# A change to a kernel

A Trainium2 kernel in raw Bass. Each change is traced through the code before it is run; then its result is given, and at the end why.

## The inputs

From the reference program:

~~~python
D_MODEL = 1024
BATCH = 1
SEQ = 256
DEPTH = 2
N_A_LAYERS = DEPTH // 2
N_B_LAYERS = DEPTH - N_A_LAYERS
CONV_WIDTH = 31
FOX_HEADS = 16
FOX_HEAD_DIM = D_MODEL // FOX_HEADS
MEM_LEN = 256
MEM_HEADS = 4
MEM_HEAD_DIM = D_MODEL // MEM_HEADS
D_FF = 4 * D_MODEL
Q_BLOCK = 128
RMS_EPS = 1e-6
LN_EPS = 1e-5
DEPTH_2 = 1
GLA_HEADS = 4
GLA_DK = D_MODEL // 16
GLA_DV = D_MODEL // 8
GLA_LOWRANK = 16
GLA_TAU = 16.0
GLA_CHUNK = 64
MOBA_HEADS = 4
MOBA_DH = 128
MOBA_BLOCK = 256
MOBA_TOPK = 3
MOBA_QCHUNK = 32
NUM_BUCKETS = 32
MAX_DISTANCE = 128
MAX_EXACT = NUM_BUCKETS // 2
D_FF_2 = 2816
FFN_RES = 0.5
EPS = 1e-6
N_MOD = 9
GLA_QK_W = GLA_HEADS * GLA_DK
GLA_V_W = GLA_HEADS * GLA_DV
MOBA_W = MOBA_HEADS * MOBA_DH
IN_SIZES = (GLA_QK_W, GLA_QK_W, GLA_V_W, GLA_LOWRANK, GLA_V_W, MOBA_W, MOBA_W, MOBA_W, D_MODEL, D_MODEL)
IN_WIDTH = sum(IN_SIZES)
_drawn_inputs = setup_inputs
def setup_inputs(seed=0):
    out = dict(first_inputs(seed))
    for name, value in second_inputs(seed + 1).items():
        if name != "x":
            out[name + "_2"] = value
    return out
def setup_inputs(seed=0):
    import zlib
    import numpy as np
    out = dict(_drawn_inputs(seed))
    spreads = {}
    factors = {'norm_mix_g': 2.958,
     'norm_mem_g': 8.0,
     'norm_memsrc_g': 8.0,
     'conv_pw1_b': 7.222,
     'conv_dw_b': 3.766,
     'conv_ln_g': 2.925,
     'conv_ln_b': 8.0,
     'kv_norm_g': 5.936,
     'b_ada_2': 6.522,
     'norm_ff1_2': 7.2,
     'norm_mix_2': 4.668,
     'b_gla_lr_2': 8.0,
     'gla_norm_2': 8.0,
     'rel_bias_2': 4.323,
     'norm_ff2_2': 7.532}
    for name, (base, spread) in spreads.items():
        noise = np.random.default_rng([zlib.crc32(name.encode()), seed]).standard_normal(out[name].shape)
        drawn = base * np.exp(spread * noise) if base else spread * noise
        out[name] = __import__('jax').numpy.asarray(drawn.astype(out[name].dtype))
    for name, factor in factors.items():
        out[name] = (out[name] * factor).astype(out[name].dtype)
    return out
~~~

## The kernel

This version passes the check below. Parts that the changes do not touch are left out, as marked.

~~~python
from contextlib import ExitStack
import numpy as np
import concourse.bass as bass
from concourse import mybir
F32 = mybir.dt.float32
F32R = mybir.dt.float32r
BF16 = mybir.dt.bfloat16
ACT = mybir.ActivationFunctionType
ALU = mybir.AluOpType
AX = mybir.AxisListType
P = 128
D = 1024
T = 256
KT = D // P
PAIRS = KT // 2
# ... lines 16 to 27 left out
RING = 4
# ... lines 29 to 31 left out
SEGMENT = KT
# ... lines 33 to 38 left out
EARLY = [("gu1", "ffa", 2), ("gu2", "ffb", 2)]
EARLY_NORMS = [norm for _, norm, _ in EARLY]
COLUMNS = [
    ("mix0", KT), ("mix1", KT), ("memq0", KT), ("memq1", KT), ("src0", KT), ("src1", KT),
    ("ff0", KT), ("ff1", KT), ("pw1_b", 2 * KT), ("dw_b", KT), ("ln_g", KT), ("ln_b", KT),
    ("pw2_b", KT), ("kv", KT), ("final1", KT), ("ffa", KT), ("mixn", KT), ("ffb", KT),
# ... lines 45 to 53 left out
class Stage:
    def __init__(self, name, kind, chunks, elems, per_acc=1):
        self.name, self.kind, self.chunks, self.elems, self.per_acc = name, kind, chunks, elems, per_acc
        self.accs = chunks // per_acc
        self.native = name in NATIVE
def plan():
    full = KT * 256
    seq = [
# ... lines 62 to 70 left out
        Stage("up1", "cols", 16, full), Stage("down1", "deep32", 16, full, 4),
        Stage("gu1", "cols", KF2, full), Stage("dn1", "deep22", 16, 11 * P, 4),
        Stage("incol0", "cols", 1, full), Stage("inlr", "rows16", 1, KT * 16), Stage("incols", "cols", 7, full),
        Stage("inrows", "rows", 4, full),
        Stage("ingates", "cols", 8, full), Stage("branch", "branch", 8, KT * P), Stage("out", "cols", 4, full),
        Stage("gu2", "cols", KF2, full), Stage("dn2", "deep22", 16, 11 * P, 4),
    ]
    ring = acc = low = 0
    early = {name: chunks for name, _, chunks in EARLY}
# ... lines 80 to 90 left out
RESIDUALS = ["pw2", "memo0", "down0", "foxo", "memo1", "down1", "dn1", "out", "dn2"]
# ... lines 92 to 109 left out
def ring_of(n):
    s = next(s for s in PLAN if not s.native and s.base <= n < s.base + s.chunks)
    return s.ring + n - s.base
NORMS = [("mix0", 0), ("mem", 0), ("memq0", 1), ("ff0", 1), ("fox", 2), ("memq1", 1),
         ("ff1", 1), ("ffa", 2), ("mixn", 1), ("ffb", 2), ("final2", 0)]
DEFERRED = {"memq0": "memq0", "up0": "ff0", "memq1": "memq1", "up1": "ff1"}
TILED_NORMS = ["memq0", "ff0", "fox", "ff1", "ffa", "mixn", "ffb", "final2"]
TILED_OPERANDS = ["memq0", "ff0", "ff1"] + EARLY_NORMS
FOLLOWS = {"pw2": "memq0", "memo0": "ff0", "down0": "fox", "foxo": "memq1", "memo1": "ff1", "down1": "ffa",
           "dn1": "mixn", "out": "ffb", "dn2": "final2"}
FOLDED = ["fox", "ffa", "mixn", "ffb", "final2"]
# ... lines 121 to 124 left out
def stat_count(q):
    return sum(1 if n in ("mix0", "mem") else 2 if n in FOLDED else PAIRS for n, _ in NORMS[:q])
LN_TABLE = 3
BESIDE_PW1 = [13, 12, 11, 11, 11, 2, 12, 0]
LN_MEAN, LN_SQUARES = 3, 6
BESIDE_SQUARES = {"fox": 5, "ffa": 0, "mixn": 3, "ffb": 0, "final2": 5}
SINGLE = ["fox", "mixn"]
ATTENTIONS = [("mem0", MEM_HEADS, MEM_HEADS), ("fox", HEADS, HEADS // 2), ("mem1", MEM_HEADS, MEM_HEADS),
# ... lines 133 to 140 stand in the diff
def elems_of(n):
    return next(s.elems for s in PLAN if not s.native and s.base <= n < s.base + s.chunks)
def x_ready(name, p):
    if name in RESIDUALS:
        return [("acc_summed", STAGE[name].acc_base + p + 1)]
    return [("x_normed", p + 1)]
def hidden_kind(name):
    return name.rstrip("012")
def hidden_base(name):
    return {"up1": STAGE["up0"].chunks, "gu2": STAGE["gu1"].chunks}.get(name, 0)
# ... lines 151 to 153 left out
def norm_index(name):
    return [n for n, _ in NORMS].index(name)
def norm_base(name):
    return PAIRS * sum(k for _, k in NORMS[:norm_index(name)])
# ... lines 158 to 170 left out
def program(nc, dram, out):
    ctx = ExitStack()
    with ctx:
# ... lines 174 to 188 left out
        hA = place("hA", [P, KT, 2 * T], F32R)
# ... lines 190 to 261 left out
        hU = phased("hU", [P, KT, 2 * T], 44, F32R)
# ... lines 263 to 311 left out
        LEVEL_SLOTS = [("incols", c) for c in range(3, 7)] + [("inrows", c) for c in range(4)] + [("ingates", 0)]
# ... lines 313 to 321 left out
        def _(sp):
# ... lines 323 to 327 left out
            def load(st, c, known):
                slot = (st.base + known) % RING
                n = st.ring + known - RING
                if n >= 0:
                    prev = next(s for s in PLAN if s.ring <= n < s.ring + s.chunks)
# ... lines 333 to 358 left out
            ada_after = {STAGE[name].ring + c + BEHIND: m + 1 for (name, c), m in ADA_TILE.items()}
            ada_after[STAGE[ADA_SLOTS[0][0]].ring] = 0
            for st in PLAN:
                numbers = range(st.ring, st.ring + st.chunks)
                if any(n in ada_after for n in numbers):
# ... lines 364 to 375 left out
        def _(pe):
# ... lines 377 to 417 left out
            def split_values():
                st = STAGE["memv1"]
                for c in range(st.chunks):
                    weights_ready(st, c)
                    pe.wait_ge(S("memory_kept"), 3 * (KT // 2) + c - 1)
                    for kt in range(KT):
# ... lines 424 to 426 left out
                        for tt in range(TT):
                            dst = acc[:, c % 2, tt, 0:T]
                            hi, lo = (hA[:, kt, i * T + tt * P:i * T + (tt + 1) * P] for i in range(2))
                            nc.tensor.matmul(dst, hi, w, start=kt == 0, stop=False, skip_group_check=True)
                            nc.tensor.matmul(dst, hi, lo_w, start=False, stop=False, skip_group_check=True)
                            mm = nc.tensor.matmul(dst, lo, w, start=False, stop=kt == KT - 1, skip_group_check=True)
# ... lines 433 to 470 left out
                        mm = nc.tensor.matmul(dst, lo_w, h[:, kt, 0, :], start=False, stop=kt == KT - 1,
                                              skip_group_check=True)
                if p == PAIRS - 1:
                    mm.then_inc(S("chunk_done"), 1)
            def early_linear(name, norm, e, u):
# ... lines 476 to 485 stand in the diff
                st = STAGE[name]
                h = h if callable(h) else tile_of(h)
                slot = (st.base + c) % RING
                if p == 0:
                    weights_ready(st, c)
# ... lines 491 to 507 left out
            def linear(name, h, ready, after=None, steps=False, parts=False, begun=(), begun_at=None):
                st = STAGE[name]
                h = h if callable(h) else tile_of(h)
                def body(c, known, half=None, pair=None, span=None):
# ... lines 512 to 518 left out
                    if st.per_acc == 1:
                        a, known_a, q = c, known, 0
                    else:
                        q = known % st.per_acc
                        a, known_a = None, known // st.per_acc
# ... lines 524 to 526 left out
                    if st.per_acc == 1 and begins:
                        acc_free(st, a, known_a)
                    elif st.per_acc > 1 and q == 0:
                        acc_free(st, known_a, known_a)
                    w = wsplit[:, slot, :, :]
                    tilewise = name in TILEWISE and known // st.per_acc == LAST
# ... lines 533 to 572 left out
                    if ends:
                        mm.then_inc(S("chunk_done"), 1)
                        if after and (st.per_acc > 1 or known < RING or st.chunks < 3 * RING):
# ... lines 576 to 597 left out
                if steps:
# ... lines 599 to 604 left out
                if st.per_acc > 1:
# ... lines 606 to 612 left out
            def pair_ready(base):
                ready = {2 * p: [(S("norm_lo"), base + p + 1)] for p in range(PAIRS)}
                for i, name in enumerate(TILED_OPERANDS):
                    if base == norm_base(name):
                        ready[KT - 2], ready[KT - 1] = [(S("tile_lo"), i + 1)], [(S("norm_lo"), base + PAIRS)]
                for i, name in enumerate(SINGLE):
                    if base == norm_base(name):
                        ready[0], ready[1] = [(S("first_lo"), i + 1)], [(S("norm_lo"), base + 1)]
                return ready
            def norm_sums(name, pairs=range(PAIRS), filler=0):
                q = norm_index(name)
                first = LAST - 1 if name in FOLDED else 0
                for p in pairs:
# ... lines 626 to 635 left out
                    if name == "ffa" and p == first:
                        pe.wait_ge(S("gain_sq"), 2)
                    for j in range(2):
# ... lines 639 to 647 left out
                        if name == "ffa":
# ... lines 649 to 655 left out
            def keep_clock(n):
                pe.wait_ge(S("ident_bf"), 1)
                for _ in range(n):
                    nc.tensor.matmul(turned[:, 0, :], ident_bf[:], mask_bf[:], start=True, stop=True)
            sums_left = {}
            def residual(name, h, ready, norm, parts=(), begun=()):
                per = STAGE[name].per_acc
                lag = 2 if per == 1 else 1
                early = []
                def after(c):
                    if norm in FOLDED and per > 1:
                        if c == LAST * per + 1:
                            early.extend(range(LAST))
                            norm_sums(norm, early)
                    elif (c + 1 - lag) % per == 0 and c + 1 > lag:
                        early.append((c + 1 - lag) // per - 1)
                        norm_sums(norm, early[-1:])
# ... lines 673 to 676 left out
                if norm in DEFERRED.values():
                    return
                if norm in EARLY_NORMS:
                    sums_left[norm] = range(len(early), PAIRS)
                    return
                norm_sums(norm, range(len(early), PAIRS - 1))
                norm_sums(norm, [LAST], filler=BESIDE_SQUARES[norm])
                if norm != "final2":
                    keep_clock(40)
            def attention(name, q, k, v, prob, probT, extra, dh, ready, leads=(), between={}, values_ready={}):
                _, n_heads, n_groups = next(a for a in ATTENTIONS if a[0] == name)
# ... lines 688 to 757 left out
            def memory_attention(layer, hl, q, k, v, prob, probT, kept, dest):
                st = STAGE[f"memq{layer}"]
                out_part = linear(f"memo{layer}", dest, memory_tiles(layer), parts=True)
                begin, chunk = linear(st.name, hl, pair_ready(norm_base(st.name)), steps=True)
# ... lines 762 to 766 left out
            for _ in range(34):
# ... lines 768 to 808 left out
            memory_attention(0, hA, mq0, mk0, lambda kt, at, n: mv0[:, kt, at:at + n], prob0, probT0,
                             (S("memory_kept"), 2 * KT), hM)
            residual("memo0", hM, memory_tiles(0), "ff0", begun=MEMORY_OPEN.values())
            linear("up0", hA, pair_ready(norm_base("ff0")))
            residual("down0", hid, {2 * c: [(S("up_lo"), c + 1)] for c in range(KF // 2)}, "fox")
            nb = norm_base("fox")
            def fox_chunk(name):
                ready = pair_ready(nb) if name == "k0" else pair_ready(nb + PAIRS) if name == "q0" else None
                return linear(f"fox{name}", hB if name[0] == "q" else hA, ready, steps=True)[1]
            _, fox_gates = linear("foxf", hA, None, steps=True)
# ... lines 819 to 900 left out
            memory_attention(1, hA, mq1, mk1, lambda kt, at, n: mv1[:, at // T, kt, at % T:at % T + n], prob1, probT1,
                             (S("memory_back"), 32), hB)
            residual("memo1", hB, memory_tiles(1), "ff1", begun=MEMORY_OPEN.values())
            linear("up1", hA, pair_ready(norm_base("ff1")))
            residual("down1", hid, {2 * c: [(S("up_lo"), hidden_base("up1") + c + 1)] for c in range(KF // 2)}, "ffa")
            early_linear("gu1", "ffa", eA, hU)
            residual("dn1", hid, {c: [(S("gu_lo"), c + 1)] for c in range(KF2)}, "mixn")
            _, in_col = linear("incol0", hA, pair_ready(norm_base("mixn")), steps=True)
            _, in_lr = linear("inlr", hA, None, steps=True)
# ... lines 910 to 965 left out
            def behind_incols(c):
# ... lines 967 to 977 left out
                else:
                    behind_mixing("incols")(c)
            def behind_mixing(stage):
                def after(c):
# ... lines 982 to 990 left out
                    elif stage == "ingates" and c == VALUES_AT:
                        gla_values()
                    elif stage == "ingates" and c == SUMS_AT:
                        gla_sums()
                return after
            _, in_chunk = linear("incols", hA, None, after=behind_incols, steps=True)
# ... lines 997 to 999 left out
            for c in range(1, STAGE["incols"].chunks):
                in_chunk(c, c)
            linear("inrows", hA, None, after=behind_mixing("inrows"))
            _, gate_chunk = linear("ingates", hA, None, after=behind_mixing("ingates"), steps=True)
# ... lines 1004 to 1027 left out
        def _(act):
            def wait(sem, value):
                act.wait_ge(S(sem), value)
# ... lines 1031 to 1038 left out
            def low(st, a, known_a, width=T):
                par = (st.acc_base + known_a) % 2
                wait("chunk_done", a * st.per_acc + (st.base + st.per_acc))
# ... lines 1042 to 1045 left out
            def linear(name, post=None, flush=None, width=T, steps=False, late=False, split=True):
                st = STAGE[name]
                def body(c, known):
                    if st.per_acc == 1:
                        if name not in RESIDUALS + WHOLE and not early_chunk(name, known):
                            low(st, c, known, width)
                        if post:
                            post(c, known)
                    elif known % st.per_acc == 0 and post:
                        post(known // st.per_acc, known // st.per_acc)
                    if st.base + known + RING < N_CHUNKS and split and not (late and known == st.chunks - 1):
                        split_hi(st, c + RING, known + RING)
                if steps:
                    return body
                if st.per_acc == 1 and name != "pw1":
                    groups(act, st.chunks, body, lead=RING, tail=RING)
                else:
                    for c in range(st.chunks):
                        body(c, c)
                if flush:
                    flush()
# ... lines 1067 to 1089 left out
            def norm_root(name):
# ... lines 1091 to 1093 left out
                if name == "ffa":
# ... lines 1095 to 1097 left out
            def norm_hi(name, dest, which=0, shift=None, pairs=range(PAIRS)):
                nb = norm_base(name) + PAIRS * which
# ... lines 1100 to 1120 left out
            def norm(name, src, ready, dests, shift=None):
# ... lines 1122 to 1126 left out
            def residual(name, norm_name, dests, shift=None):
# ... lines 1128 to 1130 left out
                early = norm_name in EARLY_NORMS
                deferred = norm_name in DEFERRED.values() or early
                def last_hi(j):
                    kt = 2 * LAST + j
                    if j == 0:
                        wait("tile_h", TILED_OPERANDS.index(norm_name) + 1)
                    else:
                        wait("norm_h", norm_base(norm_name) + PAIRS)
                    nc.scalar.activation(half_of(dests[0], 0, kt, 1), tsum[:, LAST % 2, j:j + 1, :],
                                         ACT.Copy).then_inc(S("norm_hi" if j else "tile_hi"), 1)
                def last_tiles():
                    q = norm_index(norm_name)
                    for j in range(2 if deferred and not early else 0):
                        last_hi(j)
                    for j in range(2):
# ... lines 1146 to 1151 left out
                        if j == 0 and norm_name in FOLDED:
                            wait("squares_folded", fold_count(norm_name, 2))
                        elif j == 0:
                            wait("norm_stat", stat_count(q) + LAST - 1)
                        nc.scalar.activation(aux[:, square_at(norm_name, LAST), j, :], x[:, kt, :],
# ... lines 1157 to 1159 left out
                def pair_done(p):
# ... lines 1161 to 1163 left out
                    norm_squares(norm_name, x, ready, [p])
                    if deferred:
                        norm_hi(norm_name, dests[0], pairs=[p])
                def flush():
                    if not deferred or early:
                        log_table(norm_name)
                    pair_done(PAIRS - 1)
                def post(a, ka):
                    if ka >= 1:
                        pair_done(a - 1)
                    if ka == PAIRS - 1 and deferred and not early:
                        log_table(norm_name)
                if early:
                    at = EARLY_NORMS.index(norm_name)
                    nc.scalar.activation(dests[0][:, :, 0, 0:2], twice(mod[:, shift:shift + KT]), ACT.Copy).then_inc(S("early_shift"), 1)
                linear(name, late=True, flush=flush, post=post)
                norm_root(norm_name)
                if st.base + st.chunks - 1 + RING < N_CHUNKS:
                    split_hi(st, st.chunks - 1 + RING, st.chunks - 1 + RING)
                if norm_name == "ffa":
                    wait("norm_var", norm_index("ffa") + 1)
                    inverse_root("out1_root", 0, stat[:, 0, :], aux[:, 0, 1, :], 1 / D, col("rms_eps"))
                if early:
                    norm_hi(norm_name, dests[1], 1, shift)
# ... lines 1188 to 1190 left out
                for i, dest in enumerate(dests):
                    norm_hi(norm_name, dest, i, shift)
# ... lines 1193 to 1203 left out
            def feed_forward(up):
                hi = hidden_hi(up, hid)
                n = STAGE[up].chunks
                linear(up, post=lambda c, known: hi(c - 1, known - 1) if known >= 1 else None,
                       flush=lambda: hi(n - 1, n - 1))
            def gated_feed_forward(gu):
                hi = hidden_hi(gu, hid)
                n = STAGE[gu].chunks
                def post(c, known):
                    if known >= 1:
                        hi(c - 1, known - 1)
                    par = (STAGE[gu].acc_base + known) % 2
                    wait("acc_summed", c + (STAGE[gu].acc_base + 1))
                    nc.scalar.activation(aux[:, par, 0, :], gated_tile(gu, known, par), ACT.Sigmoid,
                                         bias=early_s[:, known, 0:1] if early_chunk(gu, known) else 0.0).then_inc(S("gu_sig"), 1)
                linear(gu, post=post, flush=lambda: hi(n - 1, n - 1))
            def attention(name, scale, prob, probT, dest, leads=(), between={}):
                _, n_heads, n_groups = next(a for a in ATTENTIONS if a[0] == name)
# ... lines 1222 to 1259 left out
            def memory_attention(layer, prob, probT, dest):
                chunk = linear(f"memq{layer}", steps=True)
# ... lines 1262 to 1321 left out
            def spill_out(which):
                def after(c):
# ... lines 1324 to 1326 left out
                    beside[which, c]()
# ... lines 1328 to 1367 left out
            beside = {
# ... lines 1369 to 1380 left out
            for p in range(PAIRS):
                nc.scalar.activation(hA[:, 2 * p:2 * p + 2, 0:T], mem_h[1][:, 2 * p:2 * p + 2, :],
# ... lines 1383 to 1387 left out
            residual("pw2", "memq0", [hA])
            memory_attention(0, prob0, probT0, hM)
            residual("memo0", "ff0", [hA])
            feed_forward("up0")
            residual("down0", "fox", [hA])
# ... lines 1393 to 1396 left out
            linear("foxk0", split=False)
            linear("foxf", width=HEADS, split=False)
# ... lines 1399 to 1401 left out
            linear("foxv0", split=False)
# ... lines 1403 to 1446 left out
            residual("foxo", "memq1", [hA])
            memory_attention(1, prob1, probT1, hB)
            residual("memo1", "ff1", [hA])
# ... lines 1450 to 1453 left out
            residual("down1", "ffa", [eA, hU], shift=0)
            gated_feed_forward("gu1")
            residual("dn1", "mixn", [hA], shift=3 * KT)
            s = STAGE["dn1"]
# ... lines 1458 to 1468 left out
            def behind_incols(c, known):
                if c == 1:
                    log_sigmoid(loga[:], za[:], zl[:], "lr_z", 1)
                    wait("acc_summed", STAGE["incols"].acc_base + 1)
# ... lines 1473 to 1477 left out
                else:
                    behind_mixing("incols")(c, known)
            def behind_mixing(stage):
                def post(c, known):
# ... lines 1482 to 1487 left out
                    elif stage == "ingates" and c == VALUES_AT:
# ... lines 1489 to 1495 left out
                    elif stage == "ingates" and c == ROOT_AT:
# ... lines 1497 to 1501 left out
            linear("incols", post=behind_incols)
            linear("inrows", post=behind_mixing("inrows"))
            gate_chunk = linear("ingates", post=behind_mixing("ingates"), steps=True)
# ... lines 1505 to 1509 left out
            attention("moba", float(P) ** -0.5, prob2, probT2,
                      lambda at, n: mo[:, at:at + 1, 0:T] if at < 2 else hA[:, 4 + at:5 + at, 0:T],
# ... lines 1512 to 1515 left out
            def branch(c, known):
                wait("acc_summed", STAGE["ingates"].acc_base + c + 1)
# ... lines 1518 to 1521 left out
            linear("branch", post=branch, flush=lambda: hi(KT - 1, KT - 1), late=True)
            split_hi(st, st.chunks - 1 + RING, st.chunks - 1 + RING)
            residual("out", "ffb", [eB, hA], shift=6 * KT)
            gated_feed_forward("gu2")
            residual("dn2", "final2", [])
        @block.vector
        def _(dve):
            V = nc.vector
            def wait(sem, value):
                dve.wait_ge(S(sem), value)
            AHEAD = RING - 1
            def split_lo(st, c, known):
                n = st.base + known
                slot = n % RING
                wait("w_hi", c + (st.base + 1))
                e = elems_of(n)
                V.tensor_tensor(wsplit[:, slot, 1, 0:e], raw[:, slot, 0:e], wsplit[:, slot, 0, 0:e].bitcast(F32),
                                ALU.subtract).then_inc(S("w_lo"), 1)
            def total(st, a, known_a, dest=None, width=T):
                par = (st.acc_base + known_a) % 2
                wait("acc_low", a + (st.low_base + 1))
                dst = tsum[:, par, :, :] if dest is None else dest
                if st.name in DEFERRED:
                    t = tsum[:, par, :, :]
                    V.tensor_tensor(t, acc[:, par, :, 0:width], lowp[:, :, 0:width], ALU.add).then_inc(S("unscaled"), 1)
                    wait("unscaled", a + (scaled_base(st.name) + 1))
                    V.tensor_tensor(dst, t, spread(rstd[:], 2), ALU.mult).then_inc(S("acc_summed"), 1)
# ... lines 1549 to 1555 stand in the diff
                        before(c, known)
# ... lines 1557 to 1564 stand in the diff
                        if urgent and known == st.chunks - 1:
                            urgent()
                    elif evict and early_chunk(name, known):
                        evict(known)
                    elif last:
                        if known == 0 and name in DEFERRED:
                            wait("norm_lo", norm_base(DEFERRED[name]) + PAIRS)
                        if dest is None or name in DEFERRED:
                            done = st.base + known + AHEAD
                            wait("w_lo", N_CHUNKS if done >= N_CHUNKS else c + (st.base + AHEAD))
                        total(st, a, ka, dest(a) if dest else None, width)
                    if last and early and not combine:
                        early(a, ka)
                    if ahead:
                        split_lo(st, c + AHEAD, known + AHEAD)
                    if (name, known) in ADA_TILE:
                        ada_tile(ADA_TILE[name, known])
                    if last and post:
                        post(a, ka)
                if steps:
                    return body
                if st.per_acc == 1 and not straight:
                    groups(dve, st.chunks, body, lead=RING, tail=RING)
                else:
                    for c in range(st.chunks):
                        body(c, c)
                if flush:
                    flush()
            def operand_h(norm_name, p, src, gain):
                if p >= 2:
                    wait("norm_lo", norm_base(norm_name) + p - 1)
# ... lines 1596 to 1599 left out
            def operand_lo(norm_name, p, dest):
                wait("norm_hi", norm_base(norm_name) + p + 1)
                V.tensor_tensor(half_of(dest, 1, 2 * p, 2), tsum[:, p % 2, :, :],
                                half_of(dest, 0, 2 * p, 2).bitcast(F32), ALU.subtract).then_inc(S("norm_lo"), 1)
            def add_to_x(name, gain=None, bias=None, operand=None):
# ... lines 1605 to 1617 left out
                def last_tile(a, ka, j, scalars):
# ... lines 1619 to 1622 left out
                    elif st.per_acc == 1:
                        wait("half_done", [n for n in TILEWISE if STAGE[n].per_acc == 1].index(name) + 1)
                    else:
                        wait("chunk_done", st.base + st.chunks - st.per_acc // 2)
# ... lines 1627 to 1631 left out
                    done.then_inc(S("acc_summed" if j else "x_tile"), 1)
                    if operand:
                        i = TILED_OPERANDS.index(operand[0])
                        if j == 0:
                            wait("norm_lo", norm_base(operand[0]) + LAST - 1)
# ... lines 1637 to 1642 left out
                        for low in range(2 * j):
                            if low == 0:
                                wait("tile_hi", i + 1)
                            else:
                                wait("norm_hi", norm_base(operand[0]) + PAIRS)
                            V.tensor_tensor(half_of(dest, 1, 2 * a + low, 1), tsum[:, a % 2, low:low + 1, :],
                                            half_of(dest, 0, 2 * a + low, 1).bitcast(F32),
                                            ALU.subtract).then_inc(S("norm_lo" if low else "tile_lo"), 1)
                def combine(a, ka):
                    first = bias or gain
                    if a != LAST or name not in TILEWISE:
                        wait("chunk_done", (a + 1) * st.per_acc + st.base)
                    if a == LAST and name in TILEWISE:
                        if operand:
                            wait("norm_lo", norm_base(operand[0]) + LAST - 1)
                        for j in range(1 if st.per_acc > 1 else 0, 2):
# ... lines 1659 to 1669 left out
                norm_name = FOLLOWS[name]
# ... lines 1671 to 1684 left out
                def before(c, known):
                    if operand and known >= 1 and known % st.per_acc == 0:
                        operand_lo(operand[0], known // st.per_acc - 1, operand[1])
                    if norm_name in FOLDED and known in (2 * st.per_acc, 3 * st.per_acc):
                        p = known // st.per_acc - 1
                        wait("norm_sq", PAIRS * norm_index(norm_name) + p + 1)
                        if p == 2:
                            wait("squares_folded", fold_count(norm_name, 1))
                        if norm_name == "ffa":
                            weigh(p)
                        V.tensor_tensor(aux[:, 1, :, :], aux[:, 1, :, :], aux[:, 0, :, :],
                                        ALU.add).then_inc(S("squares_folded"), 1)
                    if st.per_acc > 1 and known == st.chunks - 2:
                        last_tile(LAST, LAST, 0, bias or gain)
                if norm_name in EARLY_NORMS:
                    i = EARLY_NORMS.index(norm_name)
                    first = operand[1]
# ... lines 1702 to 1712 stand in the diff
                V.tensor_tensor(tmp, tmp, v, ALU.mult).then_inc(S(sem), 1)
                wait(sem, n + 2)
                V.scalar_tensor_tensor(out=r, in0=tmp, scalar=1.5, in1=r, op0=ALU.add, op1=ALU.mult).then_inc(S(sem), 1)
                wait(sem, n + 3)
            def norm_scale(name):
                q = norm_index(name)
                wait("norm_root", 2 * q + 1)
                if name == "ffa":
# ... lines 1721 to 1727 left out
            def norm_apply(name, src, dest, gain, which=0, shift=None, pairs=range(PAIRS), beside={}):
                nb = norm_base(name) + PAIRS * which
                single = which == 0 and name in SINGLE
                def lo_tile(kt):
                    t, hi = tsum[:, kt // 2 % 2, kt % 2, :], dest[:, kt, 0:T].bitcast(F32)
                    if shift is None:
                        return V.tensor_tensor(dest[:, kt, T:2 * T], t, hi, ALU.subtract)
                    return V.scalar_tensor_tensor(out=dest[:, kt, T:2 * T], in0=t,
                                                  scalar=mod[:, shift + kt:shift + kt + 1], in1=hi,
                                                  op0=ALU.add, op1=ALU.subtract)
                def lo(p):
                    if p == 0 and single:
                        wait("first_hi", SINGLE.index(name) + 1)
                        lo_tile(0).then_inc(S("first_lo"), 1)
                        wait("norm_hi", nb + 1)
                        lo_tile(1).then_inc(S("norm_lo"), 1)
                        return
                    wait("norm_hi", nb + p + 1)
                    if shift is None:
                        last = V.tensor_tensor(dest[:, 2 * p:2 * p + 2, T:2 * T], tsum[:, p % 2, :, :],
                                               dest[:, 2 * p:2 * p + 2, 0:T].bitcast(F32), ALU.subtract)
                    else:
                        for j in range(2):
                            last = lo_tile(2 * p + j)
                    last.then_inc(S("norm_lo"), 1)
                for p in pairs:
                    if which or p >= 2:
                        wait("norm_lo", nb + p - 1)
                    for j in range(2):
                        kt = 2 * p + j
                        last = V.scalar_tensor_tensor(out=tsum[:, p % 2, j, :], in0=src[:, kt, :], scalar=gain(kt),
                                                      in1=rstd[:], op0=ALU.mult, op1=ALU.mult)
                        if p == 0 and j == 0 and single:
                            last.then_inc(S("first_h"), 1)
                    last.then_inc(S("norm_h"), 1)
                    if p == 0 and single:
                        lo(0)
                    elif p >= (2 if single else 1):
                        lo(p - 1)
                    if p in beside:
                        beside[p]()
                if PAIRS - 1 in pairs:
                    lo(PAIRS - 1)
            def norm(name, src, dests, shift=None):
                norm_scale(name)
                for i, (dest, gain) in enumerate(dests):
                    norm_apply(name, src, dest, gain, i, shift)
# ... lines 1775 to 1783 left out
            def lo_of(name, dest, pair):
                def lo(c, known):
                    wait(f"{hidden_kind(name)}_hi", c + (hidden_base(name) + 1))
                    par = (STAGE[name].acc_base + known) % 2
                    if pair:
                        d = hid[:].rearrange("p (c j) t -> p c j t", j=2)[:, c, :, :]
                        V.tensor_tensor(d[:, :, T:2 * T], tsum[:, par, :, :], d[:, :, 0:T].bitcast(F32),
                                        ALU.subtract).then_inc(S(f"{hidden_kind(name)}_lo"), 1)
                    else:
                        V.tensor_tensor(dest[:, c, T:2 * T], gated_tile(name, known, par), dest[:, c, 0:T].bitcast(F32),
                                        ALU.subtract).then_inc(S(f"{hidden_kind(name)}_lo"), 1)
                return lo
            def feed_forward(up, down, operand=None):
                st = STAGE[up]
                lo = lo_of(up, hid, True)
# ... lines 1799 to 1801 left out
                    wait("acc_summed", c + (st.acc_base + 1))
                    V.scalar_tensor_tensor(out=t, in0=t, scalar=0.0, in1=t, op0=ALU.max, op1=ALU.mult).then_inc(S("up_r"), 1)
                linear(up, early=lambda c, known: lo(c - 1, known - 1) if known >= 1 else None, post=square,
                       flush=lambda: lo(st.chunks - 1, st.chunks - 1))
                add_to_x(down, operand=operand)
            def early_evict(name, c):
# ... lines 1808 to 1813 stand in the diff
            def gated_feed_forward(gu, dn, gain, ahead=None, beside={}, operand=None):
                st = STAGE[gu]
                lo = lo_of(gu, hid, False)
                def gated(c, known):
                    par = (st.acc_base + known) % 2
                    t0, t1 = tsum[:, par, 0, :], tsum[:, par, 1, :]
                    wait("gu_sig", c + (hidden_base(gu) + 1))
                    if early_chunk(gu, known):
                        if known == 0:
                            t0, t1 = early_t[:, 0, :], early_t[:, 1, :]
                        wait("early_shift_kept", 2 * [g for g, _, _ in EARLY].index(gu) + known + 1)
                        V.scalar_tensor_tensor(out=t0, in0=t0, scalar=early_s[:, known, 0:1], in1=aux[:, par, 0, :],
                                               op0=ALU.add, op1=ALU.mult).then_inc(S("gu_p"), 1)
                        wait("gu_p", c + (hidden_base(gu) + 1))
                        V.scalar_tensor_tensor(out=t0, in0=t1, scalar=early_s[:, known, 1:2], in1=t0,
                                               op0=ALU.add, op1=ALU.mult).then_inc(S("gu_r"), 1)
                        return
                    V.tensor_tensor(t0, t0, t1, ALU.mult).then_inc(S("gu_p"), 1)
                    wait("gu_p", c + (hidden_base(gu) + 1))
                    V.tensor_tensor(t0, t0, aux[:, par, 0, :], ALU.mult).then_inc(S("gu_r"), 1)
# ... lines 1834 to 1841 stand in the diff
                    ahead()
                add_to_x(dn, gain, operand=operand)
            def plain(name, t, steps=False):
                return linear(name, dest=lambda a: t[:].rearrange("p (c j) t -> p c j t", j=2)[:, a, :, :],
                              steps=steps)
            def rows(name, t, steps=False):
                return linear(name, dest=lambda a: t[:].rearrange("p r (c n) -> p r c n", n=T)[:, :, a, :],
                              steps=steps)
            def attention(name, scale, prob, dest, leads=(), between={}):
                _, n_heads, n_groups = next(a for a in ATTENTIONS if a[0] == name)
# ... lines 1852 to 1890 left out
            def memory_attention(layer, queries, prob, dest):
                chunk = plain(f"memq{layer}", queries, steps=True)
# ... lines 1893 to 1987 left out
            for p in range(PAIRS):
                wait("mem_hi", p + 1)
                V.tensor_tensor(hA[:, 2 * p:2 * p + 2, T:2 * T], mem_h[1][:, 2 * p:2 * p + 2, :],
                                hA[:, 2 * p:2 * p + 2, 0:T].bitcast(F32), ALU.subtract).then_inc(S("mem_lo"), 1)
# ... lines 1992 to 1996 left out
            split_lo(STAGE["memv1"], 0, 0)
# ... lines 1998 to 2014 left out
            split_lo(STAGE["memv1"], 1, 1)
# ... lines 2016 to 2018 left out
            split_lo(STAGE["memv1"], 2, 2)
            ln_product(2)
            ln_lo(1)
            split_lo(STAGE["memv1"], 3, 3)
# ... lines 2023 to 2025 left out
            for c in range(STAGE["pw2"].chunks):
                split_lo(STAGE["pw2"], c, c)
            add_to_x("pw2", bias=lambda kt: col("pw2_b", kt), operand=("memq0", hA, lambda kt: col("memq0", kt)))
# ... lines 2029 to 2032 left out
            add_to_x("memo0", operand=("ff0", hA, lambda kt: col("ff0", kt)))
            feed_forward("up0", "down0")
            norm("fox", x, [(hA, lambda kt: col("kv", kt))])
            def fox_queries(pairs):
                norm_apply("fox", x, hB, lambda kt: col("mix1", kt), 1, pairs=pairs)
            def fox_chunk(name, split=True):
                g = int(name[1])
                dest = fv[:, :, g * T:(g + 1) * T] if name[0] == "v" else (fk if name[0] == "k" else fq)[:, 2 * g:2 * g + 2, :]
                linear(f"fox{name}", dest=lambda a: dest, split=split)
# ... lines 2042 to 2046 left out
            fox_chunk("k0", split=False)
            linear("foxf", dest=lambda a: small[:, 0, :].rearrange("p (r n) -> p r n", r=TT), width=HEADS, split=False)
# ... lines 2049 to 2055 left out
            split_lo(STAGE["foxk0"], AHEAD, AHEAD)
            fox_chunk("v0", split=False)
# ... lines 2058 to 2068 left out
            for name in ("foxf", "foxv0"):
                split_lo(STAGE[name], AHEAD, AHEAD)
# ... lines 2071 to 2086 left out
            def fox_split(name):
                split_lo(STAGE[name], AHEAD, AHEAD)
                if (name, 0) in ADA_TILE:
                    ada_tile(ADA_TILE[name, 0])
# ... lines 2091 to 2096 left out
            for s in range(FOX_PAIRS):
# ... lines 2098 to 2109 left out
                if s == FOX_PAIRS - 2:
                    split_lo(STAGE["foxo"], 3, 3)
# ... lines 2112 to 2114 left out
            add_to_x("foxo", operand=("memq1", hA, lambda kt: col("memq1", kt)))
            memory_attention(1, mq1, prob1, hB)
            add_to_x("memo1", operand=("ff1", hA, lambda kt: col("ff1", kt)))
            def modulation_parts(parts):
                wait("ada_step", 2 * SEGMENT * (max(seg for seg, _ in parts) + 1))
                for seg, gain in parts:
                    m = mod[:, SEGMENT * seg:SEGMENT * (seg + 1)]
# ... lines 2122 to 2125 left out
                        V.tensor_scalar(m, m, 0.5, None, ALU.mult).then_inc(S("mod_used"), 1)
            def modulated(seg):
                return lambda kt: mod[:, SEGMENT * seg + kt:SEGMENT * seg + kt + 1]
            modulation_parts([(1, "ffa")])
            wait("mod_used", 1)
            V.tensor_tensor(mod[:, SEGMENT:2 * SEGMENT], mod[:, SEGMENT:2 * SEGMENT], col("final1", 0, KT),
# ... lines 2132 to 2138 stand in the diff
                wait("out1_var", 1)
                wait("out1_root", 2)
                newton("out1_rstd", 0, aux[:, 1, 1, :], aux[:, 0, 1, :], var[:])
            def final1_pair(p):
                for kt in (2 * p, 2 * p + 1):
                    last = V.scalar_tensor_tensor(out=x[:, kt, :], in0=x[:, kt, :], scalar=col("final1", kt),
# ... lines 2145 to 2151 left out
            gated_feed_forward("gu1", "dn1", modulated(2), beside=final1,
                               ahead=first_gains)
            norm("mixn", x, [(hA, modulated(4))], shift=3 * SEGMENT)
# ... lines 2155 to 2162 left out
            def behind_incols(c, known):
# ... lines 2164 to 2174 left out
                else:
                    behind_mixing("incols")(c, known)
# ... lines 2177 to 2206 left out
            linear("incols", dest=lambda a: inT[:, IN_TILE[a + 1]:IN_TILE[a + 1] + 2, :], before=turned_lr,
                   post=behind_incols, straight=True)
            linear("inrows", dest=lambda a: inV[:].rearrange("p r (c n) -> p r c n", n=T)[:, :, a, :],
                   post=behind_mixing("inrows"), straight=True)
            gate_chunk = linear("ingates", dest=lambda a: gates[:, a, :, :], before=gla_variance,
                                post=behind_mixing("ingates"), steps=True)
# ... lines 2213 to 2229 left out
            def moba_out(part, at, n):
                hl = mo[:, at:at + 1, :] if at < 2 else hA[:, 4 + at:5 + at, :]
# ... lines 2232 to 2236 left out
            lo = lo_of("branch", hM, False)
            st = STAGE["branch"]
            for c in range(KT):
# ... lines 2240 to 2245 left out
                V.tensor_tensor(t, acc[:, par, :, 0:T], gates[:, c, :, :], ALU.mult).then_inc(S("acc_summed"), 1)
                wait("acc_summed", st.acc_base + c + 1)
                V.tensor_tensor(t[:, 0, :], t[:, 0, :], t[:, 1, :], ALU.add).then_inc(S("branch_r"), 1)
                if c >= 1:
                    lo(c - 1, c - 1)
                if c < KT - 2:
                    split_lo(st, c + AHEAD, c + AHEAD)
            lo(KT - 1, KT - 1)
            for c in (KT - 2, KT - 1):
                split_lo(st, c + AHEAD, c + AHEAD)
# ... lines 2256 to 2262 stand in the diff
            gated_feed_forward("gu2", "dn2", modulated(8), ahead=last_gain)
            q = norm_index("final2")
            for p in range(PAIRS):
                wait("norm_sq", PAIRS * q + p + 1)
                for kt in (2 * p, 2 * p + 1):
                    last = V.tensor_scalar(x[:, kt, :], x[:, kt, :], col("final2", kt), None, ALU.mult)
# ... lines 2269 to 2275 left out
        def _(pool):
            G = nc.gpsimd
            def wait(sem, value):
                pool.wait_ge(S(sem), value)
            wait("norm_lo", norm_base("fox") + PAIRS)
            G.memset(negc_row[:], 0.0).then_inc(S("negc_zeroed"), 1)
            wait("acc_summed", STAGE["incols"].acc_base + 3)
# ... lines 2283 to 2295 left out
    before = (i[:, None] <= i[None, :]).astype(np.float32)
# ... lines 2297 to 2328 left out
def layout(a):
# ... lines 2330 to 2334 left out
    vectors = {
# ... lines 2336 to 2340 left out
        "ffa": a["norm_ff1_2"][0], "mixn": a["norm_mix_2"][0], "ffb": a["norm_ff2_2"][0],
# ... lines 2342 to 2356 left out
    for layer in range(2):
# ... lines 2358 to 2360 left out
        out[f"down{layer}"] = np.concatenate([
            tiles(a["ff_w2"][layer], [slice(q * KT, (q + 1) * KT) for _ in range(3) for q in range(4)],
                  [slice(c * 256, (c + 1) * 256) for c in range(3) for _ in range(4)]),
# ... lines 2364 to 2370 left out
    for i in (1, 2):
        gu = np.concatenate([a[f"w_ff{i}_gate_2"][0], a[f"w_ff{i}_up_2"][0]], axis=1)
        out[f"gu{i}"] = paired(gu, KF2, KF2)
        out[f"dn{i}"] = tiles(a[f"w_ff{i}_down_2"][0], [slice(11 * (q % 2), 11 * (q % 2) + 11) for _ in range(4) for q in range(4)],
# ... lines 2375 to 2377 left out
    gq, gk, gv, glr, gog, mq, mk, mv, ga, gb = np.split(w, np.cumsum(sizes)[:-1], axis=1)
    mixing = by_columns(np.concatenate([gog, gq, gk, mq, mk], axis=1))
    out["incol0"], out["incols"] = mixing[:1], mixing[1:]
    out["inrows"] = by_columns(np.concatenate([gv, mv], axis=1))
    out["inlr"] = by_columns(glr, 16)
    out["ingates"] = paired(np.concatenate([ga, gb], axis=1), KT, KT)
# ... lines 2384 to 2402 left out
~~~

## The check

Each version is built for the chip and then run in the instruction-level simulator with its race detector on. The run must end, and the outputs must be finite and agree with the reference within bounds. A version can fail by a data race, a semaphore race, a deadlock, NaN or inf, wrong values, a read of memory that it has not written, or a refusal by the build. The simulator fills memory that was never written with NaN and refuses most reads of bytes that still belong to an earlier tile. The race detector takes semaphore waits and drains, with what follows from them, as order. Queue order serves between TensorE's matmuls and transposes, except in the row-tile case below; on another engine it does not order a compute instruction's write after an earlier compute instruction's read, whatever the distance. It also counts as data races, when nothing orders them, two engines on one PSUM bank and 32-partition quadrant, reads included; two matmuls from different row tiles of one tiling mode into one bank and quadrant; and two Pool instructions in which different Q7 cores both read or both write the same 16 partitions, the cores being counted from each operand's start partition. A wait on an engine's compute instruction covers its earlier compute instructions. Most reads of SBUF or PSUM bytes last written under another tensor's name are refused, padding included.

## Change 1, to the kernel above

~~~diff
--- before.py
+++ after.py
@@ -133,8 +133,8 @@
               ("moba", G_HEADS, G_HEADS)]
 ADA_STAGES = [("down0", range(14))] + [
     (f"fox{n}", range(1)) for n in ("k1", "q1", "v1", "k2", "q2", "v2", "k3", "q3", "v3")] + [
-    ("down1", range(14)), ("gu1", range(17)), ("dn1", (0, 2, 4, 6)), ("incols", range(3)), ("ingates", (1, 2, 3)),
-    ("gu2", range(8))]
+    ("down1", range(14)), ("gu1", range(2, 14)), ("dn1", range(3, 12)), ("incols", range(3)), ("ingates", (1, 2, 3)),
+    ("gu2", range(2, 10))]
 ADA_SLOTS = [(name, c) for name, chunks in ADA_STAGES for c in chunks]
 ADA_TILE = {slot: m for m, slot in enumerate(ADA_SLOTS)}
 assert len(ADA_SLOTS) == N_MOD * KT
@@ -476,10 +476,10 @@
                 at = norm_base(norm)
                 ready = pair_ready(at)
                 ready[0] = [(S("early_shift"), 2 * EARLY_NORMS.index(norm) + 2)] + ready[0]
-                for p in range(PAIRS):
-                    for c in range(2):
+                for c in range(2):
+                    for p in range(PAIRS):
                         early_part(name, e, c, p, ready)
-                        if (c, p) == (0, 0):
+                        if (c, p) == (0, 1):
                             norm_sums(norm, sums_left[norm])
                 linear(name, u, pair_ready(at + PAIRS), begun_at=2)
             def open_part(name, h, c, p, ready, after=None):
@@ -1549,7 +1549,7 @@
                     return
                 V.tensor_tensor(dst, acc[:, par, :, 0:width], lowp[:, :, 0:width], ALU.add).then_inc(S("acc_summed"), 1)
             def linear(name, dest=None, before=None, early=None, post=None, flush=None, width=T, straight=False,
-                       steps=False, combine=None, urgent=None, split=True, evict=None, split_first=False):
+                       steps=False, combine=None, urgent=None, split=True, evict=None, put_off=False):
                 st = STAGE[name]
                 def body(c, known):
                     if before:
@@ -1557,8 +1557,7 @@
                     last = known % st.per_acc == st.per_acc - 1
                     a, ka = (c, known) if st.per_acc == 1 else (known // st.per_acc, known // st.per_acc)
                     ahead = split and st.base + known + AHEAD < N_CHUNKS and (name, known) not in (("pw2", 0), ("foxo", 0))
-                    if split_first and known == st.chunks - 1:
-                        split_lo(st, c + AHEAD, known + AHEAD)
+                    if put_off and known >= st.chunks - 2:
                         ahead = False
                     if last and combine:
                         combine(a, ka)
@@ -1702,11 +1701,16 @@
                     wait("early_shift", 2 * i + 1)
                     V.tensor_tensor(first[:, :, 1, 0:2], twice(operand[3]), first[:, :, 0, 0:2].bitcast(F32),
                                     ALU.subtract).then_inc(S("early_shift"), 1)
-                linear(name, combine=combine, split_first=norm_name in EARLY_NORMS,
+                put_off = norm_name in EARLY_NORMS and st.per_acc == 1
+                linear(name, combine=combine, put_off=put_off,
                        before=before,
                        urgent=lambda: operand_lo(operand[0], LAST, operand[1]) if operand and name in OPEN else None)
+                if put_off:
+                    split_lo(st, st.chunks - 2 + AHEAD, st.chunks - 2 + AHEAD)
                 if operand:
                     norm_scale(operand[0])
+                if put_off:
+                    split_lo(st, st.chunks - 1 + AHEAD, st.chunks - 1 + AHEAD)
             def newton(sem, n, v, r, tmp):
                 V.scalar_tensor_tensor(out=tmp, in0=r, scalar=-0.5, in1=r, op0=ALU.mult, op1=ALU.mult).then_inc(S(sem), 1)
                 wait(sem, n + 1)
@@ -1808,6 +1812,9 @@
                 st = STAGE[name]
                 par = (st.acc_base + c) % 2
                 wait("chunk_done", st.base + c + 1)
+                if c:
+                    norm = next(n for g, n, _ in EARLY if g == name)
+                    wait("norm_lo", norm_base(norm) + 2 * PAIRS)
                 V.tensor_copy(early_s[:, c, :], acc[:, par, :, 1]).then_inc(S("early_shift_kept"), 1)
                 V.tensor_tensor(early_t[:] if c == 0 else tsum[:, par, :, :], acc[:, par, :, 2:T + 2], spread(rstd[:], 2),
                                 ALU.mult).then_inc(S("acc_summed"), 1)
@@ -1834,8 +1841,8 @@
                     if known in beside:
                         beside[known]()
                 linear(gu, early=lambda c, known: lo(c - 1, known - 1) if known >= 1 else None, post=gated,
-                       flush=lambda: lo(st.chunks - 1, st.chunks - 1), straight=(gu, 0) in ADA_TILE,
-                       evict=lambda c: early_evict(gu, c) if c else None)
+                       flush=lambda: lo(st.chunks - 1, st.chunks - 1), straight=any((gu, c) in ADA_TILE for c in range(st.chunks)),
+                       evict=lambda c: None)
                 if beside:
                     wait("x_normed", PAIRS)
                 if ahead:
@@ -2132,7 +2139,8 @@
                             ALU.mult).then_inc(S("mod_used"), 1)
             wait("mod_used", 2)
             feed_forward("up1", "down1", operand=("ffa", eA, modulated(1), mod[:, 0:KT]))
-            norm_apply("ffa", x, hU, modulated(1), 1, 0, beside={2: lambda: early_evict("gu1", 0)})
+            norm_apply("ffa", x, hU, modulated(1), 1, 0, beside={1: lambda: early_evict("gu1", 0)})
+            early_evict("gu1", 1)
             def final1_root():
                 wait("out1_root", 1)
                 V.tensor_scalar(aux[:, 1, 1, :], stat[:, 0, :], 1.0 / D, RMS_EPS, ALU.mult, ALU.add).then_inc(S("out1_var"), 1)
@@ -2256,7 +2264,8 @@
             modulation_parts([(7, "ffb")])
             wait("mod_used", 5)
             add_to_x("out", modulated(5), operand=("ffb", eB, modulated(7), mod[:, 6 * SEGMENT:7 * SEGMENT]))
-            norm_apply("ffb", x, hA, modulated(7), 1, 6 * SEGMENT, beside={2: lambda: early_evict("gu2", 0)})
+            norm_apply("ffb", x, hA, modulated(7), 1, 6 * SEGMENT, beside={1: lambda: early_evict("gu2", 0)})
+            early_evict("gu2", 1)
             def last_gain():
                 modulation_parts([(8, None)])
                 wait("mod_used", 6)
~~~

### Trace

1. Hunks in order.
 - `ADA_STAGES`: gu1 slots 0–16 become 2–13, dn1 (0,2,4,6) becomes 3–11, gu2 0–7 becomes 2–9. This affects `ada_step` timing and the SP's `ada_after`.
 - PE `early_linear`: the loops swap to chunk-outer, and `norm_sums` moves from (0,0) to (0,1). It touches the `acc` banks and `chunk_done`.
 - DVE `linear`: `split_first` becomes `put_off`, which skips the last two `split_lo` calls.
 - `add_to_x`: those two splits are re-issued around `norm_scale`, only for an early norm with `per_acc == 1`. It touches `wsplit` and `w_lo`.
 - `early_evict`: chunk 1 gains a `norm_lo` wait.
 - `gated_feed_forward`: `straight` uses `any`, and `evict` does nothing.
 - Both `norm_apply` calls: chunk 0 is evicted beside pair 1, and chunk 1 directly after the call. They touch `early_t`, `tsum`, `early_s`.

2. Does the slot count still meet the assert? It is 14 + 9 + 14 + 12 + 9 + 3 + 3 + 8 = 72 = 9·8, so it holds. Tile numbers: down1 has 23–36, gu1 37–48, dn1 49–57, incols 58–60, ingates 61–63, gu2 64–71. Before, gu1 ended at 53 and dn1 at 57.

3. Can a consumer of `mod` now wait for a tile issued later on its own engine? Segment s needs tile 8s+7. `norm("mixn", ...)` uses segments 4 and 3, so tile 39, inside gu1. Segment 5 needs 47, still inside gu1, which ends at 48. Segment 6 needs 55, which was in dn1 before and still is. Segment 7 needs 63 (ingates) and segment 8 needs 71, at gu2 chunk 9, before `last_gain` runs after the stage. `first_gains` is left out, but every segment complete after gu1 before (0–5) is complete after it now. No self-wait follows.

4. Loading: `ada_after` gets key ring + c + BEHIND for tile m+1. The keys are distinct, since the slots are distinct chunks. Tile 38 is requested behind gu1 chunk 2, where tile 37 is used, the relation used by every consecutive stage such as down1. Across the gap, tile 49 is requested behind gu1 13 and used at dn1 3. The SP's buffer wait is left out; the relation of load to use is kept. `straight` remains true for gu1 and gu2 through `any`, so chunks still run in static order.

5. PE order. `early_part` for chunk 0 runs p = 0, 1, then `norm_sums`, then p = 2, 3 with `chunk_done`; chunk 1 follows. Question: can p = 1 before the sums close a cycle? Its readiness is `ready[2]`, `norm_lo` at base+2. For "out", `before` at known 2 issues `operand_lo(..., 1, ...)`; for down1 it comes at known 8. Both precede `norm_scale` on the DVE, which is what waits for the sums through `norm_root`. The later parts wait for `tile_lo` and `norm_lo` base+4, issued in `last_tile`, also inside `add_to_x`. No cycle.

6. Accumulation: chunks 0 and 1 use opposite `par`, hence different `acc` regions, and chunk 0 was already open when the sums ran before. Reading chunk 0's `acc` while PE writes chunk 1's concerns the other `par` index. With 258 fp32 columns used per half, a half fits one 512-value bank, as the Trainium skill gives the bank size; the allocation line of `acc` is left out. Here the reads within one `par` are ordered after PE's writes by `chunk_done`.

7. The put-off splits, stage "out" with 4 chunks, base b. Known 0 splits b+3, known 1 splits b+4 (gu2 chunk 0); known 2 and 3 skip. Then `st.chunks - 2 + AHEAD` = 5 gives b+5, and after `norm_scale` 6 gives b+6. `w_lo` remains in order. ACT produces b+5 at known 1 and b+6 at known 2 (`split_hi(st, c + RING, ...)`), both before `norm_root`; only b+7 is held to after it by `late=True`. Hence the first put-off split needs nothing behind the root.

8. Does PE need b+6 before `norm_root`? Its early work uses gu2 chunks 0 and 1, that is b+4 and b+5. Both `w_lo` increments precede `norm_scale`, so the chunk 2 weights may come later. Chunk 2's first use is in `linear(..., begun_at=2)`, after the early parts. This closes the second put-off split as well.

9. down1 has `per_acc` 4, so `put_off` is false. Its last split, base+18 (gu1 chunk 2), moves from before `combine` to after it. `combine` waits for ACT's hi results and PE's down1 chunk completions. Neither rests on gu1 chunk 2. gu1 chunks 0 and 1 are split at known 13 and 14. `last_tile` at known 14 in `before` needs down1's own chunks only.

10. Eviction of chunk 0 at p = 1: `early_evict` waits for `chunk_done` base+1, writes `early_s[:, 0]` and `early_t`, and leaves `tsum` alone. PE reaches that count from operands finished in `add_to_x`, with no need of `norm_apply`'s pairs 2 and 3. DVE then continues. No deadlock.

11. Eviction of chunk 1 writes `tsum[:, par]`, which `norm_apply` used for pairs. Are its readers done? ACT's `norm_hi` reads `tsum`, and `lo` waits for `norm_hi`; the DVE reads are the `lo` instructions that increment `norm_lo`. The new wait is `norm_base(norm) + 2 * PAIRS` = base+8. The operand gives four increments (the last pair gives one `tile_lo` and one `norm_lo`), and `norm_apply` with `which` 1 gives four. `lo(PAIRS - 1)` is issued before the call, so the wait is met and covers both kinds of read. DVE order alone would not have sufficed.

12. Does the tile survive until `gated(1)`? In the body, known 0 takes `evict(known)`, now returning nothing but still truthy, so `total` is skipped. `gated(0)` works on `early_t`, and `lo(0)` on chunk 0's gated tile. Known 2 is the first `total`, at the other parity. ADA tiles no longer occur at known 0 or 1.

13. ACT's sigmoid waits for `acc_summed` c + acc_base + 1. These still rise in chunk order, and the `early_s` copy precedes the increment on DVE, so the bias read is covered. The sigmoid of chunk 1 comes after `hi(0)` on ACT, which waits for the product of chunk 0 on DVE. `aux` alternates by parity.

14. Could ACT's first hidden write hit `eA` or `eB` while PE still reads them for chunk 1, now that chunk 0 finishes early? The placements are left out. The hidden write follows `gated(0)`, which DVE issues after `early_evict(..., 1)`, whose wait is `chunk_done` base+2. All early operand reads precede it, whatever the overlay. The local name `norm` in `early_evict` shadows only within that function.

15. Nothing printed fails. The riskiest new access is the chunk 1 write to `tsum` straight after `norm_apply`; `wait("norm_lo", norm_base(norm) + 2 * PAIRS)` closes it. The residual risk is the scratch of `ada_tile` and the SP's buffer waits, which are left out. The forecast is a pass.

Verdict before the run: it passes the check (chance of passing: 82 in 100).

### Result

The version passed the check. It also gave the right result on a Trainium2 chip.

## Why change 1 passed

A near version failed with a data race:

~~~text
RaceCondition: Single-core race (core 0)
WRITE(tsum_55) without proper synchronization with prior op READ(tsum_55) which is DVE instruction #1046, but this WRITE is only synchronized with DVE instructions through #1044.
[cut]
~~~

From that version to this one:

~~~diff
--- before.py
+++ after.py
@@ -1813,4 +1813,7 @@
                 par = (st.acc_base + c) % 2
                 wait("chunk_done", st.base + c + 1)
+                if c:
+                    norm = next(n for g, n, _ in EARLY if g == name)
+                    wait("norm_lo", norm_base(norm) + 2 * PAIRS)
                 V.tensor_copy(early_s[:, c, :], acc[:, par, :, 1]).then_inc(S("early_shift_kept"), 1)
                 V.tensor_tensor(early_t[:] if c == 0 else tsum[:, par, :, :], acc[:, par, :, 2:T + 2], spread(rstd[:], 2),
~~~

The riskiest place is the eviction of chunk 1, now called straight after `norm_apply`. It writes `tsum[:, par, :, :]`, while `norm_apply`'s final `lo` instructions have just read `tsum` on the same engine. The rule that decides is the check's: on any engine but TensorE, queue order does not order a compute instruction's write after an earlier compute instruction's read. The waits inside `lo` on `norm_hi` cover ACT's reads, and the VectorE instructions before the `norm_h` increments that ACT waited for, but not the reads of the last `lo` calls themselves.

The near version differs only by `wait("norm_lo", norm_base(norm) + 2 * PAIRS)`. Its message names a WRITE of `tsum_55` after a READ, DVE instruction #1046, with order reaching only #1044. The pair is likely this eviction against a `lo_tile` read of one of the last pairs. Which pair is not settled, because the parity of `acc_base` is not printed.

The count is exact: 4 `norm_lo` increments from the operand and 4 from `norm_apply` with `which` 1 make 8. All are issued before the wait, so it cannot hang, and reaching 8 covers every earlier VectorE read.

In the kernel before the change, chunk 1 was evicted inside `linear`, after `gated(0)`. The `wait("gu_p", ...)` there is met by VectorE's own later instruction, which covers the earlier reads. Chunk 0 needs no such wait, since it goes to `early_t`.

The trace in hindsight. The forecast was right. Step 11 decided it: it named VectorE's own reads of `tsum`, counted `norm_lo` to 8 and stated that queue order would not have served; the near run bears this out. Step 5 has a false part: "The later parts wait for `tile_lo` and `norm_lo` base+4". That holds for p = 3; p = 2 waits for `norm_lo` base+3, from `operand_lo` at known 3 of "out" or known 12 of down1. These also lie inside `add_to_x`, so no cycle follows.

Steps 3, 4, 6 and 14 rested partly on left-out lines: `first_gains`, the SP's buffer wait, the layout of `acc` and the operand placements. The pass settles these doubts, and the residual one in step 15, for the check.

To carry over. When an eviction moves up to directly follow an operation on the same VectorE queue that reads its destination, look for a semaphore wait that covers that operation's last reads. Count the increments to see that the wait reaches the final one.
